# A change to a kernel

A Trainium2 kernel in Tile for eight cores. Each change is traced through the code before it is run; then its result is given, and at the end why.

## The inputs

From the reference program:

~~~python
D_MODEL = 1024
BATCH = 1
SEQ = 2048
DEPTH = 2
GRID_W = 64
CTX_LEN = 256
BRANCH_W = D_MODEL // 4
D_MIX = 4 * BRANCH_W
MLA_V_DIM = 64
MLA_HEADS = BRANCH_W // MLA_V_DIM
MLA_NOPE_DIM = 64
MLA_ROPE_DIM = 32
MLA_QK_DIM = MLA_NOPE_DIM + MLA_ROPE_DIM
MLA_Q_RANK = 192
MLA_KV_RANK = 128
GQA_HEAD_DIM = 64
GQA_HEADS = BRANCH_W // GQA_HEAD_DIM
GQA_KV_HEADS = GQA_HEADS // 2
CHUNK = 128
CM_GROUPS = 4
CM_GDIM = BRANCH_W // CM_GROUPS
FNET_GROUPS = 4
Q_BLOCK = 128
ROPE_THETA = 10000.0
EPS = 1e-6
IN_SPLITS = (
    MLA_Q_RANK, MLA_KV_RANK, MLA_ROPE_DIM, BRANCH_W,
    GQA_HEADS * GQA_HEAD_DIM, GQA_KV_HEADS * GQA_HEAD_DIM, GQA_KV_HEADS * GQA_HEAD_DIM, BRANCH_W,
    BRANCH_W, BRANCH_W, BRANCH_W,
    BRANCH_W, BRANCH_W,
)
IN_WIDTH = sum(IN_SPLITS)
SPLIT_IDX = tuple(sum(IN_SPLITS[: i + 1]) for i in range(len(IN_SPLITS) - 1))
kernel_name = "hybrid_parallel_groups_mla_gqa_gmlp_fnet_dit"
_drawn_inputs = setup_float32
def setup_float32(seed: int = 0) -> dict:
    key = jax.random.key(0)
    ks = jax.random.split(key, 24)
    f32 = jnp.float32
    def nrm(k, shape, scale):
        return jax.random.normal(k, shape, f32) * scale
    def gain(k, shape):
        return 1.0 + 0.02 * jax.random.normal(k, shape, f32)
    L, D = DEPTH, D_MODEL
    return {
        "x": nrm(ks[0], (BATCH, SEQ, D), 1.0),
        "c": nrm(ks[1], (BATCH, D), 1.0),
        "ctx": nrm(ks[2], (BATCH, CTX_LEN, D), 1.0),
        "c_ctx": nrm(ks[3], (D,), 1.0),
        "norm_g": gain(ks[4], (L, D)),
        "w_mod": nrm(ks[5], (L, D, 3 * D), 0.5 * D ** -0.5),
        "b_mod": nrm(ks[6], (L, 3 * D), 0.02),
        "w_in": nrm(ks[7], (L, D, IN_WIDTH), D ** -0.5),
        "mla_q_norm": gain(ks[8], (L, MLA_Q_RANK)),
        "mla_w_uq": nrm(ks[9], (L, MLA_Q_RANK, MLA_HEADS * MLA_QK_DIM), MLA_Q_RANK ** -0.5),
        "mla_kv_norm": gain(ks[10], (L, MLA_KV_RANK)),
        "mla_w_ukv": nrm(ks[11], (L, MLA_KV_RANK, MLA_HEADS * (MLA_NOPE_DIM + MLA_V_DIM)), MLA_KV_RANK ** -0.5),
        "mla_qn": gain(ks[12], (L, MLA_QK_DIM)),
        "mla_kn": gain(ks[13], (L, MLA_QK_DIM)),
        "gqa_qn": gain(ks[14], (L, GQA_HEAD_DIM)),
        "gqa_kn": gain(ks[15], (L, GQA_HEAD_DIM)),
        "cm_ln_g": gain(ks[16], (L, BRANCH_W)),
        "cm_ln_b": nrm(ks[17], (L, BRANCH_W), 0.02),
        "cm_w_s": nrm(ks[18], (L, CM_GROUPS, CHUNK, CHUNK), CHUNK ** -0.5),
        "cm_b_s": gain(ks[19], (L, CM_GROUPS, CHUNK)),
        "fnet_w": nrm(ks[20], (L, BRANCH_W, BRANCH_W), BRANCH_W ** -0.5),
        "w_out": nrm(ks[21], (L, D_MIX, D), D_MIX ** -0.5),
    }
def setup_float32(seed=0):
    import zlib
    import numpy as np
    out = dict(_drawn_inputs(seed))
    spreads = {}
    factors = {'ctx': 8.0,
     'c_ctx': 8.0,
     'norm_g': 7.781,
     'b_mod': 2.866,
     'mla_q_norm': 21.376,
     'mla_w_uq': 5.269,
     'mla_kv_norm': 24.051,
     'mla_qn': 8.0,
     'mla_kn': 8.0,
     'gqa_qn': 8.0,
     'gqa_kn': 8.0,
     'cm_ln_g': 8.0,
     'cm_ln_b': 8.0,
     'cm_b_s': 8.0}
    for name, (base, spread) in spreads.items():
        noise = np.random.default_rng([zlib.crc32(name.encode()), seed]).standard_normal(out[name].shape)
        drawn = base * np.exp(spread * noise) if base else spread * noise
        out[name] = __import__('jax').numpy.asarray(drawn.astype(out[name].dtype))
    for name, factor in factors.items():
        out[name] = (out[name] * factor).astype(out[name].dtype)
    return out
def setup_inputs():
    return {k: jnp.asarray(v).astype(jnp.bfloat16) for k, v in setup_float32(0).items()}
~~~

## The kernel

This version passes the check below. Parts that the changes do not touch are left out, as marked.

~~~python
import contextlib
import numpy as np
import ml_dtypes
import concourse.bass as bass
from concourse import mybir
BF = mybir.dt.bfloat16
F32 = mybir.dt.float32
HF = mybir.dt.float16
ALU = mybir.AluOpType
ACTF = mybir.ActivationFunctionType
AX = mybir.AxisListType
EPS = 1e-6
AXES = ("core_a", "core_b", "hbm")
GRP = [list(range(8))]
NT = 288
VW = 646
def input_shard_spec():
    return {
        "x": (None, AXES, None),
        "ctx": (None, AXES, None),
        "w_mod": (None, None, AXES),
        "b_mod": (None, AXES),
    }
def _bf(a):
    return np.ascontiguousarray(a).astype(ml_dtypes.bfloat16)
def _rot(d):
    r = np.zeros((d, d))
    h = d // 2
    for i in range(h):
        r[i, i + h] = -1.0
        r[i + h, i] = 1.0
    return r
def _consts():
    off, parts = {}, []
    pos = 0
    def add(name, a):
        nonlocal pos
        b = np.zeros((128, a.shape[1]))
        b[: a.shape[0]] = a
        off[name] = pos
        pos += a.shape[1]
        parts.append(b)
    add("ident", np.eye(128))
    rm = np.zeros((96, 96))
    rm[64:80, 64:80] = _rot(16)
    rm[80:96, 80:96] = _rot(16)
    add("rtm", rm.T)
    rg = np.zeros((128, 128))
    for i in range(4):
        rg[32 * i : 32 * i + 32, 32 * i : 32 * i + 32] = _rot(32)
    add("rtg", rg.T)
    ob = np.zeros((128, 128))
    ob[:64, :64] = 1
    ob[64:, 64:] = 1
    add("oblk", ob)
    add("ones", np.ones((128, 128)))
    i64 = np.arange(64)
    ang = 2 * np.pi * np.outer(i64, i64) / 64
    cc = np.kron(np.eye(2), np.cos(ang)) * (0.5 / 8)
    sc = np.kron(np.eye(2), -np.sin(ang)) * (0.5 / 8)
    add("cc", cc)
    add("sc", sc)
    return _bf(np.concatenate(parts, 1)), off, pos
def _rope_tabs():
    def tab(d, pos):
        inv = 10000.0 ** (-np.arange(0, d, 2) / d)
        a = pos[None, :] * inv[:, None]
        a = np.concatenate([a, a], 0)
        return np.cos(a), np.sin(a)
    tm = np.zeros((8, 96, 2, NT), np.float32)
    tg = np.zeros((8, 128, 2, NT), np.float32)
    tm[:, :, 0] = 1
    tg[:, :, 0] = 1
    for r in range(8):
        p = np.arange(256 * r, 256 * r + 256)
        row, col = p // 64, p % 64
        c1, s1 = tab(16, row)
        c2, s2 = tab(16, col)
        tm[r, 64:80, 0, :256], tm[r, 64:80, 1, :256] = c1, s1
        tm[r, 80:96, 0, :256], tm[r, 80:96, 1, :256] = c2, s2
        c1, s1 = tab(32, row)
        c2, s2 = tab(32, col)
        for o in (0, 64):
            tg[r, o : o + 32, 0, :256], tg[r, o : o + 32, 1, :256] = c1, s1
            tg[r, o + 32 : o + 64, 0, :256], tg[r, o + 32 : o + 64, 1, :256] = c2, s2
    return tm.reshape(8, 96, 2 * NT), tg.reshape(8, 128, 2 * NT)
def _dft_tabs():
    t = np.arange(2048).reshape(16, 128)
    out = np.zeros((8, 128, 8, 2, 2, 128), np.float32)
    outc = np.zeros((8, 128, 2, 2, 32), np.float32)
    tc_ = np.arange(256).reshape(2, 128)
    n = 1 / np.sqrt(2048.0)
    for r in range(8):
        for par in range(2):
            s = np.arange(256 * r + par, 256 * r + 256, 2)
            a = 2 * np.pi * ((t[:8, :, None] * s[None, None, :]) % 2048) / 2048
            out[r, :, :, par, 0] = np.cos(a).transpose(1, 0, 2) * n
            out[r, :, :, par, 1] = np.sin(a).transpose(1, 0, 2) * n
        s = np.arange(32 * r, 32 * r + 32)
        a = 2 * np.pi * ((tc_[:, :, None] * s[None, None, :]) % 256) / 256
        outc[r, :, :, 0] = np.cos(a).transpose(1, 0, 2) / 16
        outc[r, :, :, 1] = np.sin(a).transpose(1, 0, 2) / 16
    return _bf(out.reshape(8, 128, 4096)), _bf(outc.reshape(8, 128, 128))
def kernel(tc, ins, outs):
    nc = tc.nc
    ins = {k: v[tuple(slice(None) for _ in v.shape)] for k, v in ins.items()}
    cb_np, off, ncb = _consts()
    tm_np, tg_np = _rope_tabs()
    df_np, dfc_np = _dft_tabs()
    cb_d = nc.inline_tensor(cb_np, name="cb")
    tm_d = nc.inline_tensor(tm_np, name="tabm")
    tg_d = nc.inline_tensor(tg_np, name="tabg")
    df_d = nc.inline_tensor(df_np, name="dftx")
    dfc_d = nc.inline_tensor(dfc_np, name="dftc")
    idf_d = nc.inline_tensor(np.eye(48, dtype=np.float32), name="idf")
    ki_np = np.zeros((32, 8, 6, NT), np.float16)
    ki_np[0, :, 0:4] = 1
    ki_d = nc.inline_tensor(ki_np.reshape(32, 8 * 6 * NT), name="kinit")
    def D(t):
        return t[:] if not isinstance(t, bass.AP) else t
    with (
        tc.sbuf_pool(name="cst", bufs=1) as cst,
        tc.psum_pool(name="ps", bufs=1) as ps,
        contextlib.ExitStack() as es,
    ):
        st_es = contextlib.ExitStack()
        st = st_es.enter_context(tc.sbuf_pool(name="st", bufs=1))
        pid = nc.sync.partition_id()
        dma = nc.sync.dma_start
        def A(name="a"):
            return ps.tile([128, 512], F32, name="psa", tag="a", bufs=3)
        def MM():
            return ps.tile([128, 1024], F32, name="psm", tag="mm", bufs=2)
        def after(ins_, prev, sync=True):
            cl = mybir.DependencyClass.Sync if sync else mybir.DependencyClass.NoSync
            tc.add_manual_dep(ins_.ins, prev.ins.name, mybir.DependencyInfo(cl, mybir.DependencyReason.DATA), reason="order")
        vc0 = st.tile([16, 128], BF, name="vc0")
        dma(out=vc0[0:8, :], in_=ins["c"].rearrange("o (k p) -> (o k) p", p=128))
        dma(out=vc0[8:16, :], in_=ins["c_ctx"].rearrange("(k p) -> k p", p=128))
        cb = cst.tile([128, ncb], BF, name="cbs")
        dma(out=cb[:], in_=cb_d[:])
        wm = cst.tile([128, 2, 8, 384], BF, name="wm", tag="Vall")
        dma(out=wm[:, 0], in_=ins["w_mod"][0].rearrange("(k p) c -> p k c", p=128))
        bm = st.tile([2, 2, 384], BF, name="bm")
        dma(out=bm[:], in_=ins["b_mod"].partition_broadcast(2))
        xin = st.tile([128, 2, 1024], BF, name="xin")
        dma(out=xin[:], in_=ins["x"][0].rearrange("(h p) d -> p h d", p=128))
        cin = st.tile([32, 1024], BF, name="cin")
        dma(out=cin[:], in_=ins["ctx"][0])
        vr = st.tile([64, 128], BF, name="vr")
        nc.vector.memset(vr[:], 0.0)
        dma(out=vr[16:32, :], in_=ins["norm_g"].rearrange("l (k p) -> (l k) p", p=128))
        idf = cst.tile([48, 48], F32, name="idfs")
        dma(out=idf[:], in_=idf_d[:])
        dma(out=vr[32:34, :], in_=ins["mla_kv_norm"][:, :])
        dma(out=vr[34:36, :], in_=ins["mla_q_norm"][:, 0:128])
        dma(out=vr[36:38, 0:64], in_=ins["mla_q_norm"][:, 128:192])
        dma(out=vr[38:40, 0:96], in_=ins["mla_qn"][:, :])
        dma(out=vr[40:42, 0:96], in_=ins["mla_kn"][:, :])
# ... lines 160 to 162 left out
        WG = {"w0": (0, 352), "w1": (608, 512), "w2": (2144, 256), "w3": (352, 256), "w4": (1120, 1024), "w5": (2400, 256)}
        def load_w(l, names, W):
            for nm in names:
                c0, n = WG[nm]
                w = cst.tile([128, 8, n], BF, name=f"{nm}_{l}", tag=nm)
                if nm == "w0":
                    for d0, s0, n0 in ((224, 192, 128), (0, 0, 192), (192, 320, 32)):
                        dma(out=w[:, :, d0 : d0 + n0], in_=ins["w_in"][l, :, s0 : s0 + n0].rearrange("(k p) c -> p k c", p=128))
                else:
                    dma(out=w[:], in_=ins["w_in"][l, :, c0 : c0 + n].rearrange("(k p) c -> p k c", p=128))
                W[nm] = w
                if nm == "w0":
                    u = cst.tile([128, 2, 384], BF, name=f"wuq_{l}", tag="wuq")
                    dma(out=u[:, 0, :], in_=ins["mla_w_uq"][l, 0:128, :])
                    dma(out=u[0:64, 1, :], in_=ins["mla_w_uq"][l, 128:192, :])
                    W["uq"] = u
                    u = cst.tile([128, 512], BF, name=f"wukv_{l}", tag="wukv")
                    dma(out=u[:], in_=ins["mla_w_ukv"][l])
                    W["ukv"] = u
        def load_fw(l, W):
            fw = cst.tile([128, 2, 256], BF, name=f"fw_{l}", tag="fw")
            dma(out=fw[:], in_=ins["fnet_w"][l].rearrange("(k p) c -> p k c", p=128))
            W["fw"] = fw
        def load_wo(l):
            wo = cst.tile([128, 8, 1024], BF, name=f"wo_{l}", tag="w4")
            dma(out=wo[:], in_=ins["w_out"][l].rearrange("(k p) c -> p k c", p=128))
            return wo
        def C(nm, n, p=128, p_lo=0):
            return cb[p_lo:p, off[nm] : off[nm] + n]
        ident = C("ident", 128)
        ones = C("ones", 128)
        nc.scalar.preload_act_table_set("natural_log_exp_and_others")
        Kall = cst.tile([128, 8, 6, NT], HF, name="Kall", tag="Kall")
        Call = nc.dram_tensor("Call", [32, 8, VW + 256], BF, kind="Internal")
        Modd = [nc.dram_tensor(f"Modd{l}", [2, 8, 384], F32, kind="Internal") for l in range(2)]
        xk = cst.tile([96, 6, NT], HF, name="xk")
        xv = cst.tile([128, 2, VW], BF, name="xv")
        xc = cst.tile([32, VW + 256], BF, name="xc")
        qm = cst.tile([128, 4, NT], HF, name="qm")
        qg = cst.tile([128, 4, NT], HF, name="qg")
        nmz = cst.tile([128, 4, 2, 128], HF, name="nmz")
# ... lines 204 to 210 left out
        cps = ps.tile([128, 1024], BF, name="psb", tag="a", bufs=3)
        nc.tensor.transpose(out=cps[:, 0:16], in_=vc0[:, :], identity=C("ident", 16, 16))
        vcc = st.tile([128, 16], F32, name="vcc")
        nc.vector.tensor_copy(vcc[:], cps[:, 0:16])
        ce = st.tile([128, 16], F32, name="ce")
# ... lines 216 to 218 left out
        cs = st.tile([128, 2, 8], HF, name="cs")
        nc.vector.tensor_mul(cs[:].rearrange("p a k -> p (a k)"), ce[:], vcc[:])
        mods = cst.tile([2, 2, 384], F32, name="mods")
        modc = cst.tile([128, 2, 24, 2], F32, name="modc")
        Amod = cst.tile([128, 2, 2, 8], F32, name="Amod")
        vc_ = cst.tile([128, 64], F32, name="vcols")
        def mod_vec(l):
            mp = A()
            for k in range(8):
                nc.tensor.matmul(mp[0:2, 0:384], lhsT=cs[:, :, k], rhs=wm[:, l, k, :], start=k == 0, stop=k == 7)
            return nc.vector.tensor_add(mods[:, l, :], mp[0:2, 0:384], bm[:, l, :])
        def mod_send(l):
            with tc.collective(replica_groups=GRP, shared_outs=[Modd[l][:]], sems=1) as cc:
                (recv,) = cc.sems
                inc = cc.remote_dma_broadcast_einops(Modd[l][:], mods[:, l, :], remote_sem=recv, repeat="R p f -> S p R f")
                cc.wait_inc(recv, inc, acquire=[Modd[l][:]])
        def mod_cols(l, pool):
            mrow = pool.tile([48, 128], F32, name=f"mrow{l}", tag="mrow")
            nc.scalar.dma_start(out=mrow[:], in_=Modd[l][:].rearrange("c r (j p) -> (c r j) p", p=128))
            tp = A()
            nc.tensor.transpose(out=tp[:, 0:48], in_=mrow[:], identity=idf[:])
            nc.vector.tensor_copy(modc[:, l].rearrange("p j c -> p c j"), tp[:, 0:48].rearrange("p (c j) -> p c j", c=2))
            for cnd in range(2):
                nc.vector.scalar_tensor_tensor(
                    out=Amod[:, l, cnd, :], in0=modc[:, l, 8:16, cnd], scalar=1.0, in1=vc_[:, 16 + 8 * l : 24 + 8 * l], op0=ALU.add, op1=ALU.mult
                )
# ... lines 245 to 251 left out
        tabg = cst.tile([128, 2, NT], F32, name="tabgs")
        dma(out=tabg[:], in_=tg_d[bass.ds(pid, 1), :, :].rearrange("o p (a t) -> (o p) a t", a=2))
        tabm = cst.tile([96, 2, NT], F32, name="tabms")
        dma(out=tabm[:], in_=tm_d[bass.ds(pid, 1), :, :].rearrange("o p (a t) -> (o p) a t", a=2))
        load_w(0, ["w2", "w4"], W0)
        lng = cst.tile([128, 2, 256], BF, name="lng")
        dma(out=lng[:], in_=ins["cm_ln_g"].partition_broadcast(128))
        lnb = cst.tile([128, 2, 256], BF, name="lnb")
        dma(out=lnb[:], in_=ins["cm_ln_b"].partition_broadcast(128))
        dma(out=Kall[96:128].rearrange("p r h t -> p (r h t)"), in_=ki_d[:])
        p0 = (pid % 4) * 32
        cbs = cst.tile([1, 8, 128], BF, name="cbsr")
        dma(out=cbs[:], in_=ins["cm_b_s"].rearrange("l g p -> (l g p)").unsqueeze(0).rearrange("o (a p) -> o a p", p=128))
        cbc = cst.tile([1, 4, 32], BF, name="cbcr")
        dma(out=cbc[:], in_=ins["cm_b_s"][0:1, :, bass.ds(p0, 32)])
        load_w(0, ["w3", "w5"], W0)
        load_fw(0, W0)
        dfx = cst.tile([128, 8, 2, 256], BF, name="dfxs")
        dma(out=dfx[:], in_=df_d[bass.ds(pid, 1), :, :].rearrange("o p (a b t) -> (o p) a b t", a=8, b=2))
        dfc = cst.tile([128, 2, 64], BF, name="dfcs")
        dma(out=dfc[:], in_=dfc_d[bass.ds(pid, 1), :, :].rearrange("o p (a t) -> (o p) a t", a=2))
        xT = cst.tile([128, 8, NT], F32, name="xT")
        for k2 in range(4):
            tpx = ps.tile([128, 2, 512], BF, name="psb2", tag="a", bufs=3)
            for kk in range(2):
                k = 2 * k2 + kk
                for h in range(2):
                    nc.tensor.transpose(out=tpx[:, kk, h * 128 : h * 128 + 128], in_=xin[:, h, k * 128 : k * 128 + 128], identity=ident)
                nc.tensor.transpose(out=tpx[:, kk, 256:288], in_=cin[:, k * 128 : k * 128 + 128], identity=C("ident", 32, 32))
            if k2 % 2:
                nc.scalar.copy(xT[:, 2 * k2 : 2 * k2 + 2, :], tpx[:, :, 0:NT])
            else:
                nc.vector.tensor_copy(xT[:, 2 * k2 : 2 * k2 + 2, :], tpx[:, :, 0:NT])
        cps = ps.tile([128, 1024], BF, name="psb", tag="a", bufs=3)
        nc.tensor.transpose(out=cps[:, 0:64], in_=vr[:, :], identity=C("ident", 64, 64))
        nc.vector.tensor_copy(vc_[:], cps[:, 0:64])
        mod_cols(0, st)
        mod_vec(1)
        Vall = cst.tile([128, 8, 2 * VW], BF, name="Vall", tag="Vall")
        st_es.close()
        wk = es.enter_context(tc.sbuf_pool(name="wk", bufs=2, reuse_waits="tile"))
        cws = wk.tile([128, 8, 128], BF, name="cws", tag="t10", bufs=1)
        dma(out=cws[:], in_=ins["cm_w_s"].rearrange("l g p q -> p (l g) q"))
        cwc = wk.tile([32, 4, 128], BF, name="cwc", tag="att", bufs=1)
        dma(out=cwc[:], in_=ins["cm_w_s"][0, :, bass.ds(p0, 32), :].rearrange("g p q -> p g q"))
        def token_mix():
            wsT = cst.tile([128, 8, 128], BF, name="wsT")
            for g2 in range(2):
                tpw = ps.tile([128, 4, 128], BF, name="psb3", tag="a", bufs=3)
                for g in range(4):
                    nc.tensor.transpose(out=tpw[:, g, :], in_=cws[:, g2 * 4 + g, :], identity=ident)
                nc.vector.tensor_copy(wsT[:, g2 * 4 : g2 * 4 + 4, :], tpw[:])
            wsTc = wk.tile([128, 4, 32], BF, name="wsTc", bufs=1)
            tpw = ps.tile([128, 4, 32], BF, name="psb4", tag="a", bufs=3)
            for g in range(4):
                nc.tensor.transpose(out=tpw[:, g, :], in_=cwc[:, g, :], identity=C("ident", 32, 32))
            nc.vector.tensor_copy(wsTc[:], tpw[:])
            hot_np = np.zeros((8, 128, 2), np.float32)
# ... lines 310 to 312 left out
            hot = wk.tile([128, 2], F32, name="hots", bufs=1)
            dma(out=hot[:], in_=hot_d[bass.ds(pid, 1), :, :].rearrange("o p a -> (o p) a"))
            wsTn = cst.tile([128, 2, 4, 32], BF, name="wsTn")
            for n in range(2):
                nc.vector.tensor_scalar(wsTn[:, n, :, :], wsTc[:], hot[:, n : n + 1], None, op0=ALU.mult)
            return wsT, wsTn
        ET = mybir.EngineType
        norm = {}
        def sumsq(k):
            sq = wk.tile([128, NT], BF, name="sqx", tag="sqx", bufs=2)
            nc.scalar.activation(sq[:], xT[:, k, :], ACTF.Square)
            norm["sq", k] = sq
        def sumsq_mm(k):
            if k == 0:
                norm["ss"] = ps.tile([128, 512], F32, name="pss", tag="pv", bufs=1)
            nc.tensor.matmul(norm["ss"][:, 0:NT], lhsT=ones, rhs=norm.pop(("sq", k))[:], start=k == 0, stop=k == 7)
# ... lines 329 to 331 left out
        def layer(l, W):
            last = l == 1
            NQ = 256 if last else NT
            def gcol(i, n=128, lo=0):
                return vc_[lo:n, i : i + 1]
            sm = 96.0 ** -0.5
            sg = 64.0 ** -0.5
            gq = cst.tile([128, 2], F32, name=f"gq{l}", tag="gq")
            nc.vector.tensor_scalar_mul(gq[:, 0:1], gcol(38 + l), sm)
            nc.vector.tensor_scalar_mul(gq[:, 1:2], gcol(42 + l), sg)
            rx = wk.tile([128, NT], F32, name="rx", tag="rx", bufs=1)
            nc.scalar.activation(rx[:], norm["ss"][:, 0:NT], ACTF.Ln, bias=EPS, scale=1.0 / 1024)
            nc.scalar.activation(rx[:], rx[:], ACTF.Exp, scale=-0.5)
            hx = wk.tile([128, 8, NT], HF, name="hx", tag="hx", bufs=1)
            def proj(dst, w, c0, M, n=NT):
                for k in range(8):
                    nc.tensor.matmul(dst, lhsT=w[:, k, c0 : c0 + M], rhs=hx[:, k, 0:n], start=k == 0, stop=k == 7)
# ... lines 349 to 351 left out
            for k in range(8):
                tx = wk.tile([128, NT], F32, name="tx", tag="tx", bufs=2)
# ... lines 354 to 364 left out
            def hn_s(P, m, n, gain, tabx, s):
                g = dict(P=P, m=m, n=n)
                g["tab"] = tab = wk.tile([P, 2, m, NT], HF, name="tab", tag="pt", bufs=4)
                g["sq"] = wk.tile([P, m, NT], BF, name="sqh", tag="sq", bufs=2)
                nc.scalar.activation(g["sq"][:, :, 0:n], s, ACTF.Square)
                for i in range(2):
                    nc.vector.scalar_tensor_tensor(out=tab[:, i, :, 0:n], in0=s, scalar=gain, in1=tabx[:, i, 0:n].unsqueeze(1).broadcast_to([P, m, n]), op0=ALU.mult, op1=ALU.mult)
                return g
            def hn_n(g):
                P, m, n = g["P"], g["m"], g["n"]
                g["rs"] = wk.tile([P, m, NT], F32, name="rs_", tag="rs_", bufs=2)
                for j in range(m):
                    p = A()
                    nc.tensor.matmul(p[:, 0:n], lhsT=C("ones", 128, P) if P == 96 else C("oblk", 128), rhs=g["sq"][:, j, 0:n], start=True, stop=True)
                    nc.scalar.activation(g["rs"][:, j, 0:n], p[0:P, 0:n], ACTF.Ln, bias=EPS, scale=1.0 / (96 if P == 96 else 64))
                nc.scalar.activation(g["rs"][:, :, 0:n], g["rs"][:, :, 0:n], ACTF.Exp, scale=-0.5)
            def hn_r(g, out):
                P, m, n, tab = g["P"], g["m"], g["n"], g["tab"]
                rot = MM()[0:P, :].rearrange("p (m t) -> p m t", m=2)
                for j in range(m):
                    nc.tensor.matmul(rot[:, j, 0:n], lhsT=C("ident", P, P), rhs=tab[:, 0, j, 0:n], start=True, stop=False)
                    nc.tensor.matmul(rot[:, j, 0:n], lhsT=C("rtm", 96, 96) if P == 96 else C("rtg", 128), rhs=tab[:, 1, j, 0:n], start=False, stop=True)
                out(rot[:, 0:m, 0:n], g["rs"][:, :, 0:n])
            sqkv = wk.tile([128, NT], BF, name="sqkv", tag="sqs")
# ... lines 389 to 392 left out
            rkv = wk.tile([128, NT], F32, name="rkv", tag="rkv", bufs=1)
            nc.scalar.activation(rkv[:], sskv[:, 0:NT], ACTF.Ln, bias=EPS, scale=1.0 / 128)
            nc.scalar.activation(rkv[:], rkv[:], ACTF.Exp, scale=-0.5)
            kr = wk.tile([96, NT], HF, name="kr", tag="kr", bufs=1)
            nc.vector.tensor_copy(kr[64:96, :], pcr[64:96, 512 : 512 + NT])
            ckvn = wk.tile([128, NT], HF, name="ckvn", tag="ckvn", bufs=1)
            nc.vector.scalar_tensor_tensor(out=ckvn[:], in0=pkv[:, 0:NT], scalar=gcol(32 + l), in1=rkv[:], op0=ALU.mult, op1=ALU.mult)
            sqcq = wk.tile([128, 2, NT], BF, name="sqcq", tag="sqcq", bufs=1)
            cqs = wk.tile([128, 2, NT], F32, name="cqs", tag="cqs", bufs=1)
            nc.scalar.copy(cqs[:, 0, 0:NQ], pcr[:, 0:NQ])
            nc.vector.tensor_copy(cqs[0:64, 1, 0:NQ], pcr[0:64, 512 : 512 + NQ])
            def tok_f(ti):
                t0, tn = ((0, 128), (128, 128), (256, 32))[ti]
                pf = A()
                for k in range(8):
                    nc.tensor.matmul(pf[0:tn, 0:256], lhsT=hx[:, k, t0 : t0 + tn], rhs=W["w2"][:, k, :], start=k == 0, stop=k == 7)
                dst = xv[:, ti, 390:646] if ti < 2 else xc[:, 390:646]
                nc.scalar.copy(dst, pf[0:tn, 0:256])
            v1w = W["ukv"][:].rearrange("p (h c) -> p h c", h=4)[:, :, 64:128]
            def tok_v(ti):
                t0, tn = ((0, 128), (128, 128), (256, 32))[ti]
                p = A()
                for k in range(8):
                    nc.tensor.matmul(p[0:tn, 256:384], lhsT=hx[:, k, t0 : t0 + tn], rhs=W["w1"][:, k, 384:512], start=k == 0, stop=k == 7)
                nc.tensor.matmul(p[0:tn, 0:256], lhsT=ckvn[:, t0 : t0 + tn], rhs=v1w, start=True, stop=True)
                dst = xv[:, ti, 0:390] if ti < 2 else xc[:, 0:390]
                nc.vector.tensor_copy(dst.rearrange("p (h c) -> p h c", c=65)[:, :, 0:64], p[0:tn, 0:384].rearrange("p (h c) -> p h c", c=64))
            vn = wk.tile([128, 2, 256], BF, name="vn", tag="vn", bufs=1)
            mv = wk.tile([128, 3, 2], F32, name="mv", tag="mv", bufs=1)
            rs = wk.tile([128, 3], F32, name="rs", tag="rs", bufs=1)
            def tok_vn(ti):
# ... lines 424 to 427 left out
                st = wk.tile([128, 6], F32, name="st", tag="st")
# ... lines 429 to 432 left out
                z = wk.tile([128, 256], BF, name="z", tag="z")
# ... lines 434 to 437 left out
            def k1_s(h0):
                p = MM()
                for j in range(2):
                    h = h0 + j
                    nc.tensor.matmul(p[0:64, j * 512 : j * 512 + NT], lhsT=W["ukv"][:, h * 128 : h * 128 + 64], rhs=ckvn[:], start=True, stop=True)
                    nc.tensor.matmul(p[64:96, j * 512 : j * 512 + NT], lhsT=cb[64:96, off["ident"] + 64 : off["ident"] + 96], rhs=kr[64:96, :], start=True, stop=True)
                return hn_s(96, 2, NT, gcol(40 + l, 96), tabm, p[0:96, :].rearrange("p (m t) -> p m t", m=2)[:, :, 0:NT])
            def out_k1(h0):
                return lambda t1, rr: nc.vector.tensor_mul(xk[:, h0 : h0 + 2, :], t1, rr)
            def out_k2(t1, rr):
                nc.vector.tensor_mul(xk[0:64, 4, :], t1[0:64, 0, :], rr[0:64, 0, :])
                nc.vector.tensor_mul(xk[0:64, 5, :], t1[64:128, 0, :], rr[64:128, 0, :])
# ... lines 450 to 464 left out
            if not last:
                tok_f(2)
                tok_vn(2)
            sh_outs = [Kall[0:96].rearrange("p r h t -> p r (h t)"), Vall[:], Call[:]]
            with tc.collective(replica_groups=GRP, shared_outs=[Kall[:], Vall[:], Call[:]], sems=3) as cc:
                incs = []
                for src, dst, sem in (
                    (xk[:].rearrange("p h t -> p (h t)"), sh_outs[0], cc.sems[0]),
                    (xv[:].rearrange("p h t -> p (h t)"), sh_outs[1], cc.sems[1]),
                    (xc[:], sh_outs[2], cc.sems[2]),
                ):
                    incs.append(cc.remote_dma_broadcast_einops(dst, src, remote_sem=sem, repeat="R p f -> S p R f"))
                for sem, inc, acq in zip(cc.sems, incs, (Kall, Vall, Call)):
                    cc.wait_inc(sem, inc, acquire=[acq[:]])
            Kc = wk.tile([128, 6, 256], HF, name="Kc", tag="Kc", bufs=1)
            nc.gpsimd.tensor_copy(Kc[:].rearrange("p h (r t) -> p h r t", r=8), Kall[:, :, :, 256:288].rearrange("p r h t -> p h r t"))
            vcx = wk.tile([128, 2, VW + 256], BF, name="vcx", tag="vcx", bufs=1)
            for i in range(4):
# ... lines 483 to 486 left out
            rcq = wk.tile([128, NT], F32, name="rcq", tag="rkv", bufs=1)
            nc.scalar.activation(rcq[:, 0:NQ], sscq[:, 0:NQ], ACTF.Ln, bias=EPS, scale=1.0 / 192)
            nc.scalar.activation(rcq[:, 0:NQ], rcq[:, 0:NQ], ACTF.Exp, scale=-0.5)
            cqn = wk.tile([128, 2, NT], HF, name="cqn", tag="cqn", bufs=1)
# ... lines 491 to 495 left out
            def q1_s(h0):
                p = MM()
                for j in range(2):
                    h = h0 + j
                    nc.tensor.matmul(p[0:96, j * 512 : j * 512 + NQ], lhsT=W["uq"][:, 0, h * 96 : h * 96 + 96], rhs=cqn[:, 0, 0:NQ], start=True, stop=False)
                    nc.tensor.matmul(p[0:96, j * 512 : j * 512 + NQ], lhsT=W["uq"][0:64, 1, h * 96 : h * 96 + 96], rhs=cqn[0:64, 1, 0:NQ], start=False, stop=True)
                return hn_s(96, 2, NQ, gq[0:96, 0:1], tabm, p[0:96, :].rearrange("p (m t) -> p m t", m=2)[:, :, 0:NQ])
            def q2_s():
                p = MM()
                for j in range(2):
                    proj(p[:, j * 512 : j * 512 + NQ], W["w1"], 128 * j, 128, NQ)
                return hn_s(128, 2, NQ, gq[:, 1:2], tabg, p[:].rearrange("p (m t) -> p m t", m=2)[:, :, 0:NQ])
            def out_q1(h0):
                return lambda t1, rr: nc.vector.tensor_mul(qm[0:96, h0 : h0 + 2, 0:NQ], t1, rr)
            def out_q2(t1, rr):
                qv = qg[0:64].rearrange("p (a b) t -> p a b t", b=2)
                nc.vector.tensor_mul(qv[:, :, 0, 0:NQ], t1[0:64], rr[0:64])
                nc.vector.tensor_mul(qv[:, :, 1, 0:NQ], t1[64:128], rr[64:128])
            uT = wk.tile([128, 2, NT], BF, name="uT", tag="uT", bufs=1)
            def u_step(j):
                p = A()
                proj(p[:, 0:NQ], W["w4"], 256 + 128 * j, 128, NQ)
                nc.scalar.copy(uT[:, j, 0:NQ], p[:, 0:NQ])
            M12 = wk.tile([128, 2, 2, 256], BF, name="M12", tag="t11", bufs=1)
            def m12_step(i):
                p = A()
                nc.tensor.matmul(p[:, 0:256], lhsT=C("cc", 128), rhs=W["fw"][:, i, :], start=True, stop=True)
                nc.tensor.matmul(p[:, 256:512], lhsT=C("sc", 128), rhs=W["fw"][:, i, :], start=True, stop=True)
                nc.vector.tensor_copy(M12[:, i, :, :], p[:].rearrange("p (a c) -> p a c", a=2))
# ... lines 525 to 539 left out
            G = wk.tile([128, 8, NT], BF, name="G", tag="G", bufs=1)
            yT = wk.tile([128, 8, NT], BF, name="yT", tag="yT", bufs=1)
            def gate(i):
                wn, c0 = (("w3", 0), ("w4", 0), ("w4", 768), ("w5", 0))[i // 2]
                p = MM()
                proj(p[:, 0:NQ], W[wn], c0 + 128 * (i % 2), 128, NQ)
                th = wk.tile([128, NT], BF, name="th", tag="us")
                nc.scalar.activation(th[:, 0:NQ], p[:, 0:NQ], ACTF.Tanh, scale=0.5)
                nc.vector.scalar_tensor_tensor(out=G[:, i, 0:NQ], in0=th[:, 0:NQ], scalar=1.0, in1=p[:, 0:NQ], op0=ALU.add, op1=ALU.mult)
            def cm(j):
                wsT = mix["w"][0]
                p = A()
                for half in range(2):
                    for gg in range(2):
                        g = 2 * j + gg
                        o = p[64 * gg : 64 * gg + 64, half * 128 : half * 128 + 128]
                        nc.tensor.matmul(o, lhsT=vn[:, half, g * 64 : g * 64 + 64], rhs=wsT[:, l * 4 + g, :], start=True, stop=False)
                        nc.tensor.matmul(o, lhsT=C("ones", 64, 1), rhs=cbs[:, l * 4 + g, :], start=False, stop=True)
                us = wk.tile([128, NT], BF, name="us", tag="us")
                nc.vector.scalar_tensor_tensor(out=us[:, 0:256], in0=p[:, 0:256], scalar=0.5, in1=uT[:, j, 0:256], op0=ALU.mult, op1=ALU.mult)
                nc.vector.tensor_mul(yT[:, 4 + j, 0:256], us[:, 0:256], G[:, 4 + j, 0:256])
            def mixw():
                mix["w"] = token_mix()
            def vx(kt):
                R, half = kt // 2, kt % 2
                return Vall[:, R, half * VW : half * VW + VW]
            def kvh(h):
                return h if h < 4 else 4 + (h - 4) // 2
            def k_pass2(h, kt):
                if kt < 16:
                    R, half = kt // 2, kt % 2
                    return Kall[:, R, kvh(h), half * 128 : half * 128 + 128]
                n = kt - 16
                return Kc[:, kvh(h), n * 128 : n * 128 + 128]
            def qa(h):
                return (qm[:, h, :], 96) if h < 4 else (qg[:, h - 4, :], 64)
            def vh(h, kt):
                o = kvh(h) * 65
                if kt < 16:
                    return vx(kt)[:, o : o + 65]
                return vcx[:, kt - 16, o : o + 65]
            mxs, pts = {}, {}
            pvt = ps.tile([128, 3, 2, 65], F32, name="psv", tag="pv", bufs=1)
            att = wk.tile([128, 2, 512], BF, name="att", tag="att", bufs=1)
            def p1(h, c):
                q, _ = qa(h)
                if c == 0:
                    mxs[h] = wk.tile([128, 2, 5], F32, name="mx", tag="mx")
                mx = mxs[h]
                if c < 4:
                    for half in range(2):
                        p = A()
                        nc.tensor.matmul(p[:], lhsT=q[:, half * 128 : half * 128 + 128], rhs=Kall[:, 2 * c : 2 * c + 2, kvh(h), 0:256], start=True, stop=True)
                        nc.vector.tensor_reduce(mx[:, half, c : c + 1], p[:], axis=AX.X, op=ALU.max)
                else:
# ... lines 595 to 598 left out
                    P = 96 if h < 4 else 64
                    nc.vector.tensor_reduce(nmz[:, 2 * (h // 4) + h % 2, :, P], mx[:], axis=AX.X, op=ALU.max, negate=True)
            def row(h):
                q, P = qa(h)
                rowp = A()
                for half in range(2):
                    nc.tensor.matmul(rowp[:, half * 128 : half * 128 + 128], lhsT=nmz[:, 2 * (h // 4) + h % 2, half, :], rhs=ident, start=True, stop=True)
                nc.scalar.copy(q[P : P + 1, 0:256], rowp[P : P + 1, 0:256])
            def p2(h, c):
                q, _ = qa(h)
                m = 4 if c < 4 else 2
                pt = wk.tile([128, 4, 256], BF, name="pt", tag="pt", bufs=4)
                pts[h, c] = pt
                p = MM()
                for j in range(m):
                    nc.tensor.matmul(p[:, j * 256 : j * 256 + 256], lhsT=k_pass2(h, 4 * c + j), rhs=q[:, 0:256], start=True, stop=True)
                nc.scalar.activation(pt[:, 0:m, :], p[:, 0 : 256 * m].rearrange("p (a b) -> p a b", b=256), ACTF.Exp)
            def pv(h, c):
                pt = pts.pop((h, c))
                o = pvt[:, h % 3, :, :]
                for half in range(2):
                    for j in range(4 if c < 4 else 2):
                        kt = 4 * c + j
                        nc.tensor.matmul(o[:, half, :], lhsT=pt[:, j, half * 128 : half * 128 + 128], rhs=vh(h, kt), start=kt == 0 and half == 0, stop=kt == 17 and half == 1)
                if c == 4:
                    rec = wk.tile([128, 2, 1], F32, name="rec", tag="rec")
                    nc.vector.reciprocal(rec[:], o[:, :, 64:65])
                    nc.vector.tensor_mul(att[:, :, h * 64 : h * 64 + 64], o[:, :, 0:64], rec[:].broadcast_to([128, 2, 64]))
            def fin(i):
                tpo = ps.tile([128, 256], BF, name="psf", tag="a", bufs=3)
                for half in range(2):
                    nc.tensor.transpose(out=tpo[:, half * 128 : half * 128 + 128], in_=att[:, half, i * 128 : i * 128 + 128], identity=ident)
                nc.vector.tensor_mul(yT[:, i, 0:256], tpo[:], G[:, i, 0:256])
            FE = wk.tile([128, 4, 2, 256], BF, name="FE", tag="hx", bufs=1)
            AB = wk.tile([128, 2, 2, 256], BF, name="AB", tag="t10", bufs=1)
            fv = Vall[:].rearrange("p r (h c) -> p r h c", h=2)[:, :, :, 390:646]
            dft = {}
            def fold():
                nc.vector.tensor_add(FE[:], fv[:, 0:4], fv[:, 4:8])
                nc.vector.tensor_sub(fv[:, 4:8], fv[:, 0:4], fv[:, 4:8])
            def dft_step(i):
                if i == 0:
                    dft["p"] = MM()
                ct, par, q = i // 4, (i // 2) % 2, i % 2
                for kt in range(4 * q, 4 * q + 4):
                    src = FE[:, kt // 2, kt % 2, :] if par == 0 else fv[:, 4 + kt // 2, kt % 2, :]
                    nc.tensor.matmul(dft["p"][:, ct * 512 + par * 256 : ct * 512 + par * 256 + 256], lhsT=src[:, ct * 128 : ct * 128 + 128], rhs=dfx[:, kt, par, :], start=kt == 0, stop=kt == 7)
            def dft_out():
                for ct in range(2):
                    nc.scalar.copy(AB[:, ct].rearrange("p m (s two) -> p two m s", two=2), dft["p"][:, ct * 512 : ct * 512 + 512].rearrange("p (two m s) -> p two m s", two=2, m=2))
            def dft_fin(j):
                p = A()
                i = 0
                for ct in range(2):
                    for m in range(2):
                        nc.tensor.matmul(p[:, 0:256], lhsT=M12[:, ct, m, j * 128 : j * 128 + 128], rhs=AB[:, ct, m, :], start=i == 0, stop=i == 3)
                        i += 1
                nc.vector.tensor_mul(yT[:, 6 + j, 0:256], p[:, 0:256], G[:, 6 + j, 0:256])
            cx = {}
            def ctx_s1(hb):
                p = A()
                for i in range(4):
                    h = 4 * hb + i
                    q, P = qa(h)
                    nc.tensor.matmul(p[32 * i : 32 * i + 32, 0:256], lhsT=q[:, 256:288], rhs=Kc[:, kvh(h), :], start=True, stop=True)
                cx[hb] = wk.tile([128, 1], HF, name="nmc", tag="nm")
                nc.vector.tensor_reduce(cx[hb][:], p[:, 0:256], axis=AX.X, op=ALU.max, negate=True)
            def ctx_row(hb):
                rowp = A()
                P = 96 if hb == 0 else 64
                nc.tensor.matmul(rowp[P : P + 1, 0:128], lhsT=cx[hb][:], rhs=ident, start=True, stop=True)
                dst = (qm if hb == 0 else qg)[P : P + 1, :, 256:288]
                nc.vector.tensor_copy(dst, rowp[P : P + 1, 0:128].rearrange("p (h t) -> p h t", h=4))
            def ctx_s2():
                p = A()
                for h in range(8):
                    q, P = qa(h)
                    for n in range(2):
                        o = (h * 2 + n) * 32
                        nc.tensor.matmul(p[:, o : o + 32], lhsT=k_pass2(h, 16 + n), rhs=q[:, 256:288], start=True, stop=True)
                cx["pt"] = wk.tile([128, 16, 32], BF, name="ptc", tag="ptc", bufs=1)
                nc.scalar.activation(cx["pt"][:], p[:].rearrange("p (a b) -> p a b", b=32), ACTF.Exp)
                cx["att"] = wk.tile([32, 512], BF, name="attc", tag="attc", bufs=1)
            def ctx_pv(hb):
                pvc = A()
                pvv = pvc[0:32, 0:260].rearrange("p (h c) -> p h c", c=65)
                for i in range(4):
                    h = 4 * hb + i
                    for n in range(2):
                        nc.tensor.matmul(pvv[:, i, :], lhsT=cx["pt"][:, h * 2 + n, :], rhs=vh(h, 16 + n), start=n == 0, stop=n == 1)
                rec = wk.tile([32, 4, 1], F32, name="recc", tag="recc")
                nc.vector.reciprocal(rec[:], pvv[:, :, 64:65])
                nc.vector.tensor_mul(cx["att"][:, hb * 256 : hb * 256 + 256].rearrange("p (h c) -> p h c", c=64), pvv[:, :, 0:64], rec[:].broadcast_to([32, 4, 64]))
            def ctx_tr():
                tpc = ps.tile([128, 4, 32], BF, name="psc", tag="a", bufs=3)
                for i in range(4):
                    nc.tensor.transpose(out=tpc[:, i, :], in_=cx["att"][:, i * 128 : i * 128 + 128], identity=C("ident", 32, 32))
                nc.vector.tensor_mul(yT[:, 0:4, 256:288], tpc[:], G[:, 0:4, 256:288])
            def ctx_cm(j):
                p = A()
                for gg in range(2):
                    g = 2 * j + gg
                    o = p[64 * gg : 64 * gg + 64, 0:32]
                    for n in range(2):
                        nc.tensor.matmul(o, lhsT=vcx[:, n, VW + g * 64 : VW + 64 + g * 64], rhs=mix["w"][1][:, n, g, :], start=n == 0, stop=False)
                    nc.tensor.matmul(o, lhsT=C("ones", 64, 1), rhs=cbc[:, g, :], start=False, stop=True)
                us = wk.tile([128, NT], BF, name="us", tag="us")
                nc.vector.scalar_tensor_tensor(out=us[:, 0:32], in0=p[:, 0:32], scalar=0.5, in1=uT[:, j, 256:288], op0=ALU.mult, op1=ALU.mult)
                nc.vector.tensor_mul(yT[:, 4 + j, 256:288], us[:, 0:32], G[:, 4 + j, 256:288])
            def ctx_f1():
                cx["AB"] = wk.tile([128, 2, 64], BF, name="ABc", tag="ABc", bufs=1)
                p = A()
                for ct in range(2):
                    for kt in range(2):
                        nc.tensor.matmul(p[:, ct * 64 : ct * 64 + 64], lhsT=vcx[:, kt, 390 + ct * 128 : 518 + ct * 128], rhs=dfc[:, kt, :], start=kt == 0, stop=kt == 1)
                nc.vector.tensor_copy(cx["AB"][:].rearrange("p a b -> p (a b)"), p[:, 0:128])
            def ctx_f2():
                p = A()
                for j in range(2):
                    i = 0
                    for ct in range(2):
                        for m in range(2):
                            nc.tensor.matmul(p[:, j * 32 : j * 32 + 32], lhsT=M12[:, ct, m, j * 128 : j * 128 + 128], rhs=cx["AB"][:, ct, m * 32 : m * 32 + 32], start=i == 0, stop=i == 3)
                            i += 1
                nc.vector.tensor_mul(yT[:, 6:8, 256:288], p[:, 0:64].rearrange("p (a b) -> p a b", a=2), G[:, 6:8, 256:288])
            extra = {i: [lambda i=i: gate(i)] for i in range(7)}
            extra[7] = [lambda: gate(7)]
            extra[10] = [lambda: cm(0)]
            extra[13] = [lambda: cm(1)]
            for i in range(8):
                extra[41 + i] = [lambda i=i: dft_step(i)]
            extra[40] = [fold]
            extra[49] = [dft_out]
            extra[50] = [lambda: dft_fin(0), lambda: dft_fin(1)]
            if not last:
                extra[9] = [mixw]
                extra[12] = [lambda: ctx_s1(0)]
                extra[14] = [lambda: ctx_s1(1), lambda: ctx_row(0)]
                extra[16] = [lambda: ctx_row(1)]
                extra[18] = [ctx_s2]
                extra[21] = [lambda: ctx_pv(0)]
                extra[23] = [lambda: ctx_pv(1)]
                extra[26] = [ctx_tr]
                extra[28] = [lambda: ctx_cm(0)]
                extra[31] = [lambda: ctx_cm(1)]
                extra[33] = [ctx_f1]
                extra[36] = [ctx_f2]
            if True:
                for s in range(51):
                    if s < 40:
                        p1(s // 5, s % 5)
                    if s >= 5 and s % 5 == 0 and s <= 40:
                        row(s // 5 - 1)
                    if 0 <= s - 7 < 40:
                        p2((s - 7) // 5, (s - 7) % 5)
                    if 0 <= s - 9 < 40:
                        pv((s - 9) // 5, (s - 9) % 5)
                    for fn in extra.get(s, ()):
                        fn()
                    t = s - 10 - 9
                    if t >= 0 and t % 10 == 1:
                        fin(t // 10)
                fin(3)
            if not last:
                nc.scalar.preload_act_table_set("natural_log_exp_and_others")
            wo = load_wo(l)
            xo = None
            if last:
                xo = wk.tile([128, 8, 256], BF, name="xo", tag="hx", bufs=1)
            for d in range(8):
                p = A()
                for k in range(8):
                    nc.tensor.matmul(p[:, 0:NQ], lhsT=wo[:, k, d * 128 : d * 128 + 128], rhs=yT[:, k, 0:NQ], start=k == 0, stop=k == 7)
                gtx = modc[:, l, 16 + d, 0:1]
                dst = xo[:, d, :] if last else xT[:, d, 0:256]
                nc.vector.scalar_tensor_tensor(out=dst, in0=p[:, 0:256], scalar=gtx, in1=xT[:, d, 0:256], op0=ALU.mult, op1=ALU.add)
                if not last:
                    nc.vector.scalar_tensor_tensor(out=xT[:, d, 256:288], in0=p[:, 256:288], scalar=modc[:, l, 16 + d, 1:2], in1=xT[:, d, 256:288], op0=ALU.mult, op1=ALU.add)
                    sumsq(d)
                    if d:
                        sumsq_mm(d - 1)
                        if d == 7:
                            sumsq_mm(7)
            return xo
        with tc.manual_schedule(engines={ET.PE, ET.DVE, ET.Activation}):
            layer(0, W0)
        mod_send(1)
        mod_cols(1, wk)
        W1 = {}
        load_w(1, list(WG), W1)
        load_fw(1, W1)
        with tc.manual_schedule(engines={ET.PE, ET.DVE, ET.Activation}):
            xo = layer(1, W1)
        xtm = wk.tile([128, 2, 1024], BF, name="xtm", tag="G", bufs=1)
        for h in range(2):
            tpo = ps.tile([128, 8, 128], BF, name="pso", tag="a", bufs=3)
            for d in range(8):
                nc.tensor.transpose(out=tpo[:, d, :], in_=xo[:, d, h * 128 : h * 128 + 128], identity=ident)
            nc.vector.tensor_copy(xtm[:, h, :], tpo[:].rearrange("p a b -> p (a b)"))
        ov = outs[0][0].rearrange("(r h p) d -> p r h d", r=8, h=2)
        oall = [cst.tile([128, 8, 1024], BF, name="oall0", tag="Kall"), cst.tile([128, 8, 1024], BF, name="oall1", tag="Vall")]
        with tc.collective(replica_groups=GRP, shared_outs=[o[:] for o in oall], sems=2) as cc:
            for h in range(2):
                inc = cc.remote_dma_broadcast_einops(oall[h][:], xtm[:, h, :], remote_sem=cc.sems[h], repeat="R p f -> S p R f")
                cc.wait_inc(cc.sems[h], inc, acquire=[oall[h][:]])
        for h in range(2):
            for r in range(0, 8, 2):
                dma(out=ov[:, r : r + 2, h], in_=oall[h][:, r : r + 2, :])
~~~

## The check

Each version is built for the chip and then run in the instruction-level simulator with its race detector on. The run must end, and the outputs must be finite and agree with the reference within bounds. A version can fail by a data race, a semaphore race, a deadlock, NaN or inf, wrong values, a read of memory that it has not written, or a refusal by the build. The simulator fills memory that was never written with NaN and refuses most reads of bytes that still belong to an earlier tile. Tile gives a tile its slot at its first write; tiles of one tag take their slots in the order in which the code first writes them, while other ready work may be reordered; a deadlock over slots is found when the kernel is built.

## Change 1, to the kernel above

~~~diff
--- before.py
+++ after.py
@@ -3,6 +3,8 @@
 import ml_dtypes
 import concourse.bass as bass
 from concourse import mybir
+from concourse.libnrt import PhysicalAddress
+from concourse.replica_groups import get_dma_mask_from_physical, logical_to_physical_core_id
 BF = mybir.dt.bfloat16
 F32 = mybir.dt.float32
 HF = mybir.dt.float16
@@ -762,9 +764,17 @@
             if not last:
                 nc.scalar.preload_act_table_set("natural_log_exp_and_others")
             wo = load_wo(l)
-            xo = None
+            xo, xtm = None, []
             if last:
                 xo = wk.tile([128, 8, 256], BF, name="xo", tag="hx", bufs=1)
+            def to_tokens(i):
+                t = wk.tile([128, 2, 256], BF, name="xtm", tag="xtm", bufs=4)
+                tpo = ps.tile([128, 2, 256], BF, name="pso", tag="mm", bufs=2)
+                for h in range(2):
+                    for d in range(2):
+                        nc.tensor.transpose(out=tpo[:, h, d * 128 : d * 128 + 128], in_=xo[:, 2 * i + d, h * 128 : h * 128 + 128], identity=ident)
+                nc.scalar.copy(t[:], tpo[:])
+                xtm.append(t)
             for d in range(8):
                 p = A()
                 for k in range(8):
@@ -779,7 +789,11 @@
                         sumsq_mm(d - 1)
                         if d == 7:
                             sumsq_mm(7)
-            return xo
+                elif d % 2 == 0 and d:
+                    to_tokens(d // 2 - 1)
+                elif d == 7:
+                    to_tokens(3)
+            return xtm
         with tc.manual_schedule(engines={ET.PE, ET.DVE, ET.Activation}):
             layer(0, W0)
         mod_send(1)
@@ -788,19 +802,23 @@
         load_w(1, list(WG), W1)
         load_fw(1, W1)
         with tc.manual_schedule(engines={ET.PE, ET.DVE, ET.Activation}):
-            xo = layer(1, W1)
-        xtm = wk.tile([128, 2, 1024], BF, name="xtm", tag="G", bufs=1)
-        for h in range(2):
-            tpo = ps.tile([128, 8, 128], BF, name="pso", tag="a", bufs=3)
-            for d in range(8):
-                nc.tensor.transpose(out=tpo[:, d, :], in_=xo[:, d, h * 128 : h * 128 + 128], identity=ident)
-            nc.vector.tensor_copy(xtm[:, h, :], tpo[:].rearrange("p a b -> p (a b)"))
+            xtm = layer(1, W1)
         ov = outs[0][0].rearrange("(r h p) d -> p r h d", r=8, h=2)
-        oall = [cst.tile([128, 8, 1024], BF, name="oall0", tag="Kall"), cst.tile([128, 8, 1024], BF, name="oall1", tag="Vall")]
-        with tc.collective(replica_groups=GRP, shared_outs=[o[:] for o in oall], sems=2) as cc:
-            for h in range(2):
-                inc = cc.remote_dma_broadcast_einops(oall[h][:], xtm[:, h, :], remote_sem=cc.sems[h], repeat="R p f -> S p R f")
-                cc.wait_inc(cc.sems[h], inc, acquire=[oall[h][:]])
-        for h in range(2):
-            for r in range(0, 8, 2):
-                dma(out=ov[:, r : r + 2, h], in_=oall[h][:, r : r + 2, :])
+        oA = cst.tile([128, 3, 8, 512], BF, name="oA", tag="Kall")
+        oB = cst.tile([128, 8, 512], BF, name="oB", tag="Vall")
+        land = [oA[:, 0], oA[:, 1], oA[:, 2], oB[:]]
+        with tc.collective(replica_groups=GRP, shared_outs=[oA[:], oB[:]], sems=4) as cc:
+            for arm in tc.SwitchCoreId([ET.Pool]):
+                me = arm.logical % 8
+                root = PhysicalAddress.from_phys(logical_to_physical_core_id(arm.logical - me, arm.node_id_4), node_id=arm.node_id_4)
+                mask = get_dma_mask_from_physical(int(arm) % 128, root.phys)
+                for i in range(4):
+                    cc.remote_dma(land[i][:, me, :], xtm[i][:].rearrange("p h c -> p (h c)"), remote_sem=cc.sems[i], pid=root.pnc, routing_id=root.rid, dma_engine_mask=mask)
+                if me == 0:
+                    n = sum(
+                        get_dma_mask_from_physical(logical_to_physical_core_id(arm.logical + r, arm.node_id_4), root.phys).bit_count() for r in range(8)
+                    )
+                    for i in range(4):
+                        cc.wait_inc(cc.sems[i], n, acquire=[land[i]])
+        for i in range(4):
+            dma(out=ov[:, :, :, i * 256 : i * 256 + 256], in_=land[i].rearrange("p r (h c) -> p r h c", h=2))
~~~

### Trace

1. Hunks, in order.
   - Imports: `PhysicalAddress`, `get_dma_mask_from_physical` and `logical_to_physical_core_id`. No memory.
   - `xo, xtm = None, []` and `to_tokens(i)`: new tag "xtm" in `wk` (4 slots of `[128, 2, 256]` BF) and a BF tile `pso` in PSUM tag "mm". Reads `xo`, copies on ScalarE.
   - Loop over `d`: calls `to_tokens` in layer 1 and returns `xtm`.
   - Tail: the transposes into tag "G" go. `oall0/1` become `oA` (tag "Kall") and `oB` (tag "Vall"). The broadcast becomes one remote DMA per quarter to a root, with 4 semaphores, and only `me == 0` waits. Four output DMAs replace eight.

2. Loop arms. `elif d % 2 == 0 and d` sits at the level of the `if not last:` that holds `sumsq(d)`, so it runs only for layer 1.
   - d=0, 1: nothing. d=2: `to_tokens(0)`. d=4: `to_tokens(1)`. d=6: `to_tokens(2)`. d=7: `to_tokens(3)`.
   - Call i reads `xo[:, 2 * i + d, ...]`, planes 2i and 2i+1. For i=0, planes 0 and 1 are written at d=0 and 1; for i=3, planes 6 and 7 are both written before the call at d=7.
   - No plane is read early, because each `scalar_tensor_tensor` into `dst` precedes the call and Tile adds the DVE-to-PE wait.

3. Are the transposes legal? `in_` is `[128, 128]` BF and `ident` is `[128, 128]` BF. The output is BF at byte columns h*512 + d*256: unit step, even length, 4-byte aligned. The Trainium skill's PSUM page says a transpose of 2-byte elements then lands each element at its own address. ScalarE reads BF from PSUM and writes BF to SBUF, which the same page allows.

4. PSUM banks. "a" takes 3, "mm" takes 2 slots of 2 banks, "pv" takes 1, so 8 in all. `pso` needs 1024 B inside a 4096 B slot, so the tag does not grow. The last "mm" users before `pso` are the `p2` tiles, freed by their Exp, and `dft["p"]`, freed by `dft_out` at s=49. `pso` 0 and 1 take the two slots, and `pso` 2 waits for the copy of `pso` 0, which comes earlier in ACT order. No cycle.

5. "xtm" slots: four tiles and four slots, all held to the collective. None is recycled, so no slot wait arises. Tag "hx" with bufs=1 goes hx, FE, xo. FE's last reader is a `dft_step` matmul at s=48, before `xo` is written.

6. SBUF space. The old `xtm` lay in "G"; the new tag adds 4 × 1024 = 4096 B.
   - cst: cbs 1728, Vall 20672, idf 192, w0 5632, w1 8192, w2/w3/w5 12288, w4 16384, wuq/wukv/fw 3584, Kall 27648, xk 3456, xv 2592, xc 1824, qm/qg 4608, nmz 2048, mods/modc/Amod/vcols 3840, tabg/tabm 4608, lng/lnb 2048, cbs/cbc 2304, dfx/dfc 8448, xT 9216, wsT/wsTn 2560, gq 32. Sum 143904.
   - wk: t10, att and t11 6144; wsTc/hots 288; sqx, rx, tx 4608; hx 4608; pt 4 × 2304 = 9216; sq 2304; rs_ 4608; sqs, rkv, kr, ckvn 3456; sqcq, cqs, cqn 4608; vn, z 2048; Kc 3072; vcx 3616; uT, us 2304; G, yT 9216; ptc, attc 2048; ABc 256; mrow 1024; small ones about 450. Sum about 63870.
   - Total about 207780, and 211870 after the change. The Trainium skill's SBUF page gives about 208 KiB usable. About 1 KiB remains on the printed tiles. Omitted lines could hold another tile, so this is a risk, not a finding.

7. Landing sizes. `oA` is 3·8·512·2 = 24576 B, inside Kall's 27648. `oB` is 8192 B, inside 20672. Neither tag grows.

8. Layout. Each `xtm[i]` is `[128, (h c)]` = `[128, 512]`, and `land[i][:, me, :]` is `[128, 512]`. The output takes `land[i].rearrange("p r (h c) -> p r h c", h=2)`, `[128, 8, 2, 256]`, into `ov[:, :, :, i*256 : i*256+256]` of the same shape. Column d*128+p of quarter i is channel i*256 + d*128 + p, which matches. Dim 0 alone carries partitions.

9. Semaphores. Each arm issues four DMAs, with quarter i raising `cc.sems[i]` on the root. The root waits for `n`, the sum over r=0..7 of the mask's bit count toward `root.phys`. Sender r's mask comes from `int(arm) % 128` and the summed one from `logical_to_physical_core_id(arm.logical + r, ...)`; these agree if `int(arm)` is the physical id, which the lines do not show. Each quarter has its own semaphore and one wait, so no increment of another quarter can satisfy it.

10. Can a sender write into root memory still being read as Kall or Vall? `oA` and `oB` are in `shared_outs`, the same declaration as the earlier gather used; a collective's ready signals are what its peers wait for. The Kall reads in `p2` and the Vall reads in `pv` and `dft_step` are traced accesses ahead of the slot's release. No unordered write appears in the printed lines.

11. Who writes `land` on cores 1 to 7? Every arm sends to `pid=root.pnc`, and `root` is `arm.logical - me`. For me=3 the destination is core 0's `land[i][:, 3, :]`; nothing targets core 3's own `oA` or `oB`. For me=0, all eight rows on core 0 are filled. The removed `remote_dma_broadcast_einops` with "S p R f" filled every core's copy.

12. Do cores 1 to 7 read `land`? The last loop, `for i in range(4): dma(out=ov[...], in_=land[i]...)`, lies outside `SwitchCoreId` and outside `if me == 0`. So core 3 runs all four DMAs and reads 8 × 1024 B per partition and quarter. The only acquire of `land[i]` is in `cc.wait_inc(..., acquire=[land[i]])` under `if me == 0`, so core 3 neither waits for nor receives data.

13. What lies there on core 3? `oA` occupies the "Kall" slot, whose last writes are layer 1's K gather. `oB` occupies the "Vall" slot, with V and fnet values and `fold`'s differences. The bytes are initialised, and finite fp16 patterns are not bf16 NaN (an all-ones bf16 exponent needs an all-ones fp16 exponent), so NaN is not the route. They belong to the earlier tiles Kall and Vall, and the check refuses such a read. Without that refusal, seven cores would store old K and V bytes as output, and only a reader confined to core 0 would miss it.

14. Weighing. The order, layout, PSUM and tag changes close. Space is tight but fits on the printed tiles, and the increment count rests on helpers not shown. The fault met on every schedule is the unguarded output DMA of `land` on the seven non-root cores, where nothing wrote `oA` or `oB`. The forecast is a read of bytes that still hold another tile's data. What stays open is whether the ownership check follows a collective's declared outputs on cores that receive nothing; if it counts them as written and only core 0's output is compared, the version passes.

Verdict before the run: it reads memory that it has not written, or goes out of bounds (chance of passing: 35 in 100).

### Result

The version read memory that it had not written, or went out of bounds.

~~~text
concourse.bass_interp.WorkerFailure: Worker process crashed during simulation: 2 (exit code 1), 3 (exit code 1), 4 (exit code 1), 6 (exit code 1), 7 (exit code 1), 8 (exit code 1)
Worker 2 raised RuntimeError: Attempt to read data for sbuf tensor oA_3585 (id: 336) accessed memory that's potentially conflicting with
- Kall_133 (line 197, id: 14)
(The other workers' errors are in this exception's `raised`, and on stderr.)
~~~

## Trying a fix

Steps 12 and 13 found this fault. The message's `oA_3585` is the landing tile and `Kall_133` the tile whose bytes it would read; six workers raised errors. Only the root may drain `land`, so the repair guards the output DMAs by core, after the collective.

~~~diff
--- before.py
+++ after.py
@@ -821,4 +821,6 @@
                     for i in range(4):
                         cc.wait_inc(cc.sems[i], n, acquire=[land[i]])
-        for i in range(4):
-            dma(out=ov[:, :, :, i * 256 : i * 256 + 256], in_=land[i].rearrange("p r (h c) -> p r h c", h=2))
+        for arm in tc.SwitchCoreId([ET.Pool]):
+            if arm.logical % 8 == 0:
+                for i in range(4):
+                    nc.gpsimd.dma_start(out=ov[:, :, :, i * 256 : i * 256 + 256], in_=land[i].rearrange("p r (h c) -> p r h c", h=2))
~~~

Only the core that receives all eight rows now reads `land`, and each of its four DMAs still waits for the count `n` of its quarter. The other cores hold no read of `oA` or `oB`. No tile or byte is added. Two risks stay: the output may be compared on every core, and a second switch with empty arms may be refused by the build. Neither looks likely, since the change sends everything to one root. Chance of passing: 72 in 100.

The patched version passed the check.

The run confirms that confining the reads of `land` to the root is enough, and that a second switch in which only the root's arm holds instructions builds. It does not show a chip's behaviour, where the patched version was not run. The patch cures the fault and keeps the gather to one root. It gives up the `nc.sync` queue for these four DMAs, which Pool now issues. The existing `if me == 0` arm might be another place for them.

## Why change 1 failed

The deciding rule, that bytes still belonging to an earlier tile may not be read, comes from the check. Before the change, the broadcast with `repeat="R p f -> S p R f"` filled every core's landing tiles, so every core could run the output DMAs.

On a chip nothing would refuse it: seven cores would send old K and V bytes to `ov`. Whether that spoils a result depends on whose `outs` is used, which is not printed.

The trace in hindsight. The forecast was right. Steps 11 to 13 decided it, in that the pushes reach only the root while the output DMAs run everywhere.

Step 12, "core 3 neither waits for nor receives data", is false in its first half, and step 1's "only `me == 0` waits" is false in the same way. `cc.wait_inc` only declares a count; a read after the join waits for the largest announced count, and the join pads core 3 up to it. Only the data is missing.

Step 5, "FE's last reader is a `dft_step` matmul at s=48", is false: `FE` is read only with `par == 0`, last at i=5, so s=46. Its conclusion stands.

Step 13 puts `fold`'s differences among what `oB` would read. They lie in `fv[:, 4:8]`, from byte 4 × 2584 = 10336 of the slot on, past the 8192 bytes of `oB`. The bytes there are still Vall's, so the finding stands.

Step 14's doubt, whether declared outputs count as written on cores that receive nothing, is settled: they do not. The patched version passed with only the root of the group storing to `ov`, so the check does not need the other cores' stores. Step 9 rested on a guess about `int(arm)`, and step 6 on printed tiles only; the patched version passed with both unchanged.

To carry over. When an all-core broadcast becomes a gather to one core, check that every core which still reads the landing buffers has had those bytes written, and confine the other reads to the receiving core's arm; a count padded at the join is no sign that data arrived.
